# A change to a kernel

A Trainium2 kernel in raw Bass. Each change is traced through the code before it is run; then its result is given, and at the end why.

## The inputs

From the reference program:

~~~python
D_MODEL = 1024
BATCH = 1
SEQ = 512
DEPTH = 1
DEC_BATCH = 1
DEC_SEQ = 512
PAST_LEN = 128
GRID_W = 64
N_MIXERS = 3
EPS = 1e-6
NA_HEADS = 16
NA_HEAD_DIM = D_MODEL // NA_HEADS
NA_MAX_KH = 8
NA_KW = 16
POOL_WINDOWS = (2, 4, 8, 16)
POOL_GROUPS = 4
POOL_GROUP_DIM = D_MODEL // POOL_GROUPS
GLA_HEADS = 4
GLA_DK = D_MODEL // 2
GLA_DV = D_MODEL
GLA_HEAD_K = GLA_DK // GLA_HEADS
GLA_HEAD_V = GLA_DV // GLA_HEADS
GLA_GATE_RANK = 16
GLA_GATE_TAU = 16.0
GLA_CHUNK = 64
GLA_IN_WIDTH = 2 * GLA_DK + 2 * GLA_DV + 2 * GLA_GATE_RANK
N_EXPERTS = 16
EC_CAPACITY = 2
D_EXPERT = 2048
kernel_name = 'hybrid_bidir_encoder_na_pool_gla_ec'
_drawn_inputs = setup_inputs
def setup_inputs(seed: int = 0) -> dict:
    key = jax.random.key(seed)
    ks = jax.random.split(key, 24)
    n_a, n_b, n_c = _mixer_counts()
    nrm = jax.random.normal
    f32 = jnp.float32
    return {
        'x_prompt': nrm(ks[0], (BATCH, SEQ, D_MODEL), f32),
        'x_sample': nrm(ks[1], (DEC_BATCH, DEC_SEQ, D_MODEL), f32),
        'norm_mix_g': 1.0 + 0.02 * nrm(ks[2], (DEPTH, D_MODEL), f32),
        'norm_ffn_g': 1.0 + 0.02 * nrm(ks[3], (DEPTH, D_MODEL), f32),
        'final_norm_g': 1.0 + 0.02 * nrm(ks[4], (D_MODEL,), f32),
        'na_w_qkv': nrm(ks[5], (n_a, D_MODEL, 3 * D_MODEL), f32) * D_MODEL ** -0.5,
        'na_rpb': 0.02 * nrm(ks[6], (n_a, NA_HEADS, 2 * NA_MAX_KH - 1, 2 * NA_KW - 1), f32),
        'na_w_o': nrm(ks[7], (n_a, D_MODEL, D_MODEL), f32) * D_MODEL ** -0.5,
        'pool_w': nrm(ks[8], (n_b, POOL_GROUPS, POOL_GROUP_DIM, POOL_GROUP_DIM), f32) * POOL_GROUP_DIM ** -0.5,
        'pool_scale': 1.0 + 0.02 * nrm(ks[9], (n_b, D_MODEL), f32),
        'gla_w_in': nrm(ks[10], (n_c, D_MODEL, GLA_IN_WIDTH), f32) * D_MODEL ** -0.5,
        'gla_w_gate_f': nrm(ks[11], (n_c, GLA_GATE_RANK, GLA_DK), f32) * GLA_GATE_RANK ** -0.5,
        'gla_b_gate_f': 0.1 * nrm(ks[12], (n_c, GLA_DK), f32),
        'gla_w_gate_b': nrm(ks[13], (n_c, GLA_GATE_RANK, GLA_DK), f32) * GLA_GATE_RANK ** -0.5,
        'gla_b_gate_b': 0.1 * nrm(ks[14], (n_c, GLA_DK), f32),
        'gla_norm_g': 1.0 + 0.02 * nrm(ks[15], (n_c, GLA_DV), f32),
        'gla_w_o': nrm(ks[16], (n_c, GLA_DV, D_MODEL), f32) * GLA_DV ** -0.5,
        'router_w': nrm(ks[17], (DEPTH, D_MODEL, N_EXPERTS), f32) * D_MODEL ** -0.5,
        'moe_w_gate': nrm(ks[18], (DEPTH, N_EXPERTS, D_MODEL, D_EXPERT), f32) * D_MODEL ** -0.5,
        'moe_w_up': nrm(ks[19], (DEPTH, N_EXPERTS, D_MODEL, D_EXPERT), f32) * D_MODEL ** -0.5,
        'moe_w_down': nrm(ks[20], (DEPTH, N_EXPERTS, D_EXPERT, D_MODEL), f32) * D_EXPERT ** -0.5,
    }
def setup_inputs(seed=0):
    import zlib
    import numpy as np
    out = dict(_drawn_inputs(seed))
    spreads = {}
    factors = {'norm_mix_g': 5.91, 'norm_ffn_g': 3.479, 'final_norm_g': 2.87, 'na_rpb': 7.863}
    for name, (base, spread) in spreads.items():
        noise = np.random.default_rng([zlib.crc32(name.encode()), seed]).standard_normal(out[name].shape)
        drawn = base * np.exp(spread * noise) if base else spread * noise
        out[name] = __import__('jax').numpy.asarray(drawn.astype(out[name].dtype))
    for name, factor in factors.items():
        out[name] = (out[name] * factor).astype(out[name].dtype)
    return out
~~~

## The kernel

This version passes the check below. Parts that the changes do not touch are left out, as marked.

~~~python
import numpy as np
import concourse.bass as bass
from concourse import mybir
from contextlib import ExitStack
F32 = mybir.dt.float32
F32R = mybir.dt.float32r
U32 = mybir.dt.uint32
ALU = mybir.AluOpType
ACT = mybir.ActivationFunctionType
AX = mybir.AxisListType
P = 128
D = 1024
T = 512
TRUNKS = 2
GRID_W = 64
ROWS = T // GRID_W
KW = 16
KH = 8
HEADS = 16
HD = D // HEADS
E = 16
CAP = 2 * T // E
F = 2048
EPS = 1e-6
MASKED = -1e30
KC = D // P
TILES = T // P
QCOLS = GRID_W // TILES
WIN = 2 * P
WIN_COL = [min(max(QCOLS * i - KW // 2, 0), GRID_W - WIN // ROWS) for i in range(TILES)]
KIND = [0, 1, 1, 2]
PAIRED = 2
HALF_TILES = TILES // 2
GROUP = 4
GROUPS = HEADS // GROUP
GC = GROUP * HD
RAW_SLOTS = 8
SLOTS = 4
PAIR = 2048
HALF = F // 2
BANK = 512
LINE = 512
FRONT_Q = TRUNKS * GROUPS
GU_PAIRS = 8
# ... lines 45 to 55 left out
SLOT = {"pre": dict(q=0, k=1), "first": dict(v=2, q=3, k=0), "inner": dict(v=1, w=2, q=3, k=0), "last": dict(v=1, w=2, o=3)}
FRONT_PAIRS = TRUNKS * len(PAIRS)
ROUTER_BANKS = (2, 6)
NORM_BANKS = (2, 3, 6, 7)
FIRST_BANKS = (5, 2, 3, 6, 7, 4, 0, 1)
# ... lines 61 to 66 stand in the diff
    if g is None:
        return at
    return at + pre + {"first": 0, "inner": first + (g - 1) * inner, "last": first + (GROUPS - 2) * inner}[stage_name(g)]
def turn(b, g, job):
    jobs = STAGES["pre" if g is None else stage_name(g)]
    at = [n for n, _ in jobs].index(job)
    bank = jobs[at][1]
# ... lines 74 to 78 left out
HT_AFTER = 6
QUARTER = 32
# ... lines 81 to 86 stand in the diff
    wqkv_v = w_qkv.rearrange("(k p) n -> p k n", p=P)
    wo_v = w_o.rearrange("(k p) n -> p k n", p=P)
    with ExitStack() as ctx:
        def sb(name, shape, dt=F32):
            return ctx.enter_context(nc.sbuf_tensor(name, shape, dt))
        def sem(name):
            return ctx.enter_context(nc.semaphore(name))
        ident = sb("ident", [P, P])
        rw = sb("rw", [P, KC, QUARTER])
        adder = sb("adder", [P, E])
        aff = sb("aff", [P, TILES, 2, TRUNKS * E])
# ... lines 98 to 110 left out
        topv = sb("topv", [LISTS, CAP])
        topi = sb("topi", [LISTS, CAP], U32)
        topt_all = sb("topt", [P, 3, CAP], U32)
        gv_all = sb("gv", [P, 2, CAP])
        gi = sb("gi", [LISTS, 2, CAP])
        topt, gv = topt_all[0:LISTS, :, :], gv_all[0:LISTS, :, :]
        pick = topt_all[:, :, 0:TRUNKS * E].bitcast(F32)
        lows = topt_all[:, 0:2, TRUNKS * E:CAP].bitcast(F32)
# ... lines 119 to 124 stand in the diff
            ut_high = front.enter_context(nc.sbuf_tensor("ut_high", [P, KC * T], F32R, align_bytes=LINE))
            ut_rest = front.enter_context(nc.sbuf_tensor("ut_rest", [P, KC * T], F32R, align_bytes=LINE))
        xt_high, xt_rest = sb_line("xt_high", [P, D], F32R), sb_line("xt_rest", [P, D], F32R)
# ... lines 128 to 134 left out
        early = sb_line("early", [P, TILES * D])
        v = sb_line("v", [P, TILES, GC])
        grow = sb_line("grow", [P, D])
        with ExitStack() as attention:
            v_off = attention.enter_context(nc.sbuf_tensor("v_off", [P, TILES - 1, GC], F32, align_bytes=LINE))
            bias_sb = attention.enter_context(nc.sbuf_tensor("bias_sb", [P, 2, 3, WIN], F32, align_bytes=LINE))
            ot_high = attention.enter_context(nc.sbuf_tensor("ot_high", [P, 2, T], F32R, align_bytes=LINE))
            ot_rest = attention.enter_context(nc.sbuf_tensor("ot_rest", [P, 2, T], F32R, align_bytes=LINE))
# ... lines 143 to 145 left out
        kt = early[:, 2 * T:4 * T].rearrange("p (m t) -> p m t", m=2)
        bias_of = (bias_sb, early[:, 4 * T:4 * T + PAIRED * 3 * WIN].rearrange("p (a c k) -> p a c k", a=PAIRED, c=3))
        scores = [arena[:, r, :].rearrange("p (i k) -> p i k", i=TILES) for r in (3, 0)]
# ... lines 149 to 155 stand in the diff
        silu = xh[:, 1, :]
# ... lines 157 to 161 left out
        ps = ctx.enter_context(nc.psum_tensor("ps", [P, 8 * BANK], F32))
        def bank(b, n=1):
            return ps[:, b * BANK:(b + n) * BANK]
# ... lines 165 to 172 left out
        raw_in = [sem(f"raw_in{j}") for j in range(RAW_SLOTS)]
        voff_in = sem("voff_in")
        h_out = sem("h_out")
        u_out = sem("u_out")
        gathered = sem("gathered")
# ... lines 178 to 182 left out
        high_done = sem("high_done")
        rest_done = sem("rest_done")
        pair_used = sem("pair_used")
# ... lines 186 to 195 left out
        scaled = sem("scaled")
# ... lines 197 to 201 left out
        max_done = sem("max_done")
# ... lines 203 to 216 left out
        lg_step = sem("lg_step")
        lexp_done = sem("lexp_done")
        aff_done = sem("aff_done")
        afft_mm = sem("afft_mm")
        top_step = sem("top_step")
# ... lines 222 to 228 stand in the diff
        last_in = sem("last_in")
# ... lines 230 to 248 left out
        def wait_copied(eng, b, g, job):
            bank, before = turn(b, g, job)
            eng.wait_ge(free[bank], before + 1)
# ... lines 252 to 254 left out
        def head_count(b, g):
            return HEADS * b + GROUP * g
        @block.sync
        def _(sp):
# ... lines 259 to 262 left out
            def gate_up_rows(e, h, jj):
                rows_ = (w_gate, w_up)[jj % 2][bass.ds(e * D + (jj // 2) * 2 * P, 2 * P), h * HALF:(h + 1) * HALF]
                return rows_.rearrange("(k p) n -> p k n", p=P)
            def down_rows(e, h, jj):
                return w_down[bass.ds(e * F + h * HALF + jj * 2 * P, 2 * P), :].rearrange("(k p) n -> p k n", p=P)
            def load_pair(e, i, src):
                sp.wait_ge(rest_done, SLOTS * (body_q(e, i) - RAW_SLOTS // SLOTS) + i % SLOTS + 1)
                r = i % RAW_SLOTS
                sp.dma_start(raws[r].rearrange("p (k n) -> p k n", k=src.shape[1]), src).then_inc(raw_in[r], 16)
            def load_first(i):
                if i < SLOTS:
                    return load(FRONT_Q, i, gate_up_rows(0, 0, i))
                if i < SLOTS + 2:
                    sp.wait_ge(voff_in, 32 * TRUNKS * GROUPS)
                elif i == SLOTS + 2:
# ... lines 278 to 283 stand in the diff
                if n >= FRONT_PAIRS:
                    return load_first(n - FRONT_PAIRS)
                what, g = PAIRS[n % len(PAIRS)]
                if what == "w":
                    src = wo_v[:, 2 * g:2 * g + 2, :]
                else:
                    c = "qkv".index(what) * D + g * GC
                    src = wqkv_v[:, :, c:c + GC]
# ... lines 292 to 317 left out
            for b in range(TRUNKS):
# ... lines 319 to 333 left out
                load_bias(b, GROUPS, 1)
# ... lines 335 to 346 stand in the diff
                for n in (2 * c, 2 * c + 1):
                    i = 2 * (n % 2)
                    sp.dma_start(h_rows[c][:, i:i + 2, :], h_dram[2 * n * P:2 * (n + 1) * P, :].rearrange("(i p) d -> p i d", p=P)).then_inc(h_in[n], 16)
                for jj in (2 * c, 2 * c + 1):
                    load_pair(E - 1, GU_PAIRS + D_PAIRS + jj, down_rows(E - 1, 1, jj))
            for t in range(FIN_TILES):
                sp.wait_ge(fin_done, t + 1)
# ... lines 354 to 357 left out
        def _(pool):
# ... lines 359 to 365 left out
            for b in range(TRUNKS):
                if b:
                    pool.wait_ge(u_out, 32 * b)
                    pool.wait_ge(h_out, 16 * b)
                    pool.dma_start(*rows_of(xh, x, b)).then_inc(xh_in, 16)
                if b + 1 < TRUNKS:
                    pool.wait_ge(s_mm, HEADS * (b + 1))
                    for i in range(TILES):
# ... lines 374 to 379 stand in the diff
                pool.dma_start(src, out).then_inc(h_out, 16)
                pool.wait_ge(grow_in, 16)
                for i in range(TILES):
                    pool.wait_ge(scaled, TILES * b + i + 1)
                    nc.gpsimd.tensor_tensor(arena[:, i, :], arena[:, i, :], grow[:, :], ALU.mult).then_inc(xs_done, 1)
                    if i % 2:
                        pool.wait_ge(xs_done, TILES * b + i + 1)
                        out, src = rows_of(arena, u_dram, b, i - 1, i + 1)
# ... lines 388 to 399 stand in the diff
                    gather(e + 1)
                if e:
                    pool.wait_ge(scattered, 16 * e)
                    pool.sem_inc(ys_free, 1)
                pool.wait_ge(ys_done, e + 2)
                pool.indirect_dma_start(h_dram, bass.IndirectOffsetOnAxis(ap=rows[:, e:e + 1], axis=0), ys, None,
                                        compute_op=ALU.add).then_inc(scattered, 16)
# ... lines 407 to 413 left out
        def _(act):
            def high(q, j):
                act.wait_ge(raw_in[j], 16 * (q + 1))
                nc.scalar.copy(w_high[:, j, :], raw[:, j, :]).then_inc(high_done, 1)
# ... lines 418 to 422 left out
            def root(c):
                act.wait_ge(var_done, c + 2)
                cols = slice(TILES * c, TILES * (c + 1) if c < 3 * TRUNKS else TILES * c + 1)
# ... lines 426 to 448 left out
            def next_high(b, g, what, last_job, q):
                wait_full(act, b, g, last_job)
                high(q, SLOT["pre" if g is None else stage_name(g)][what])
# ... lines 452 to 478 left out
            def scale_h(b):
                act.wait_ge(rstd_done, b + 1)
                act.wait_ge(rt_used, TILES * (b + 1))
                for i in range(TILES):
                    at = TILES * (TRUNKS + b) + i
                    nc.scalar.activation(arena[:, i, :], xh[:, i, :], ACT.Copy, scale=rstd[:, at:at + 1]).then_inc(scaled, 1)
            def exp_logits(b):
                act.wait_ge(lg_step, 3 * (b + 1))
                nc.scalar.activation(lg[:, :, :], lg[:, :, :], ACT.Exp).then_inc(lexp_done, 1)
            def group(b, g):
                A = head_count(b, g)
                kind = stage_name(g)
# ... lines 491 to 503 stand in the diff
                    copy_pt(A, 1)
# ... lines 505 to 523 left out
                else:
# ... lines 525 to 527 left out
                    split_ot(A, g, 0)
# ... lines 529 to 535 stand in the diff
            first_root(0)
# ... lines 537 to 544 left out
            for b in range(TRUNKS):
# ... lines 546 to 556 left out
                for i in range(1, TILES - 1):
# ... lines 558 to 563 stand in the diff
                h_squares(b, TILES - 1)
                root(TRUNKS + b)
                copy_part(b, TILES - 1)
                if b + 1 == TRUNKS:
                    exp_logits(b)
# ... lines 569 to 587 stand in the diff
            def hidden_high(s):
                act.wait_ge(ht_mm, s + 1)
                nc.scalar.copy(ht_high[:, :], bank(6, 2)).then_inc(hth_done, 1)
            def result(e, used_by_down):
                act.wait_ge(pair_used, used_by_down)
                act.wait_ge(ys_free, e + 1)
                nc.scalar.activation(ys, bank(4, 2), ACT.Copy, scale=gate_w[:, bass.ds(e, 1)]).then_inc(ys_done, 1)
# ... lines 595 to 606 stand in the diff
            hidden_high(0)
            act.wait_ge(gate_done, TRUNKS)
# ... lines 609 to 646 left out
        def _(dve):
            def rest(q, j, r=None):
                dve.wait_ge(high_done, SLOTS * q + j + 1)
                nc.vector.tensor_tensor(w_rest[:, j, :], raws[j if r is None else r], w_high[:, j, :].bitcast(F32), ALU.subtract).then_inc(rest_done, 1)
# ... lines 651 to 749 left out
            def split_x(b):
                for kc in range(KC):
                    dve.wait_ge(uth_done, KC * b + kc + 1)
                    k = NORM_BANKS[kc % 4] if b else FIRST_BANKS[kc]
                    nc.vector.scalar_tensor_tensor(out=ut_rest[:, kc * T:(kc + 1) * T], in0=bank(k),
                                                   scalar=g_col[:, kc:kc + 1], in1=ut_high[:, kc * T:(kc + 1) * T].bitcast(F32),
                                                   op0=ALU.mult, op1=ALU.subtract).then_inc(utr_done, 1)
            def before_groups(b):
                copy_k(b, None, 0)
                rest(SLOTS * b + 1, 0)
                copy_k(b, None, 1)
            def group(b, g):
# ... lines 762 to 786 stand in the diff
                    rest(at, SLOT[kind]["v"])
# ... lines 788 to 801 left out
                    rest(at, SLOT[kind]["q"])
# ... lines 803 to 810 stand in the diff
                    biased(A, b, g, 3)
# ... lines 812 to 822 left out
                    if b + 1 < TRUNKS:
                        x_squares(b + 1, 3)
# ... lines 825 to 831 stand in the diff
                    add_out(b, g, "o", 5, 7)
# ... lines 833 to 836 left out
                        x_scale(b + 1, 2, 3)
# ... lines 838 to 843 stand in the diff
            rest(0, 0)
            split_x(0)
            for j in range(1, SLOTS):
                rest(0, j)
            before_groups(0)
# ... lines 849 to 854 stand in the diff
            for b in range(TRUNKS):
# ... lines 856 to 878 left out
                nc.vector.reciprocal(lstat[:, b, 2, :], lstat[:, b, 1, :]).then_inc(aff_done, 1)
                dve.wait_ge(aff_done, 3 * b + 2)
                nc.vector.tensor_tensor(aff[:, :, :, b * E:(b + 1) * E],
                                        lg[:, :, :].rearrange("p i (a n) -> p i a n", a=1).broadcast_to([P, TILES, 2, E]),
                                        lstat[:, b, 2, :].rearrange("p (i a n) -> p i a n", a=1, n=1).broadcast_to([P, TILES, 2, E]),
                                        ALU.mult).then_inc(aff_done, 1)
# ... lines 885 to 943 stand in the diff
                dve.wait_ge(hth_done, s + 1)
                nc.vector.tensor_tensor(ht_rest[:, :], bank(6, 2), ht_high[:, :].bitcast(F32), ALU.subtract).then_inc(htr_done, 1)
# ... lines 946 to 954 stand in the diff
            with dve.Fori(0, E - 1) as e:
                rests(e, AHEAD, HT_AFTER)
# ... lines 957 to 998 left out
        def _(pe):
# ... lines 1000 to 1048 left out
            def score(A, b, g, hh):
# ... lines 1050 to 1058 left out
                for i in range(HALF_TILES):
                    tile = HALF_TILES * half + i
                    lo = WIN_COL[tile] * ROWS
                    for a in range(PAIRED):
                        at, on = (HALF_TILES * a + i) * WIN, slice(a * HD, (a + 1) * HD)
# ... lines 1064 to 1073 left out
            def values(A, b, g, hh):
                p, half = hh // 2, hh % 2
                pe.wait_ge(pt_dve, A + hh + 1)
                pe.wait_ge(pt_act, A + hh + 1)
                if half == 0 and not (isinstance(A, int) and A + hh == 0):
                    pe.wait_ge(ot_done, 2 * (GROUPS * b + g) + p)
                if hh == 0:
# ... lines 1081 to 1086 stand in the diff
                    for c in range(2):
                        for a in range(PAIRED):
                            at, head = (HALF_TILES * a + i) * WIN + c * P, PAIRED * p + a
# ... lines 1090 to 1093 left out
            def group(b, g):
                A = head_count(b, g)
                kind = stage_name(g)
# ... lines 1097 to 1132 left out
                    project_t(b, g, "k1", n + 3)
# ... lines 1134 to 1139 stand in the diff
                    score(A, b, g, 3)
# ... lines 1141 to 1150 left out
                    pe.wait_ge(ot_done, 2 * (GROUPS * b + g + 1))
# ... lines 1152 to 1155 left out
                    turn_h(b, 1)
# ... lines 1157 to 1162 stand in the diff
                    project_out(b, g, "o", 7, 8, n + 2)
# ... lines 1164 to 1169 left out
                    quarter_logits(b, 3)
# ... lines 1171 to 1176 stand in the diff
                    if i >= 2:
                        pe.wait_ge((rt_act, rt_dve)[half], TILES * b + i - 1)
                    for kc in range(half * KC // 2, (half + 1) * KC // 2):
# ... lines 1180 to 1182 left out
            def quarter_logits(b, i):
                pe.wait_ge(rw_done, 3)
                pe.wait_ge(rt_act, TILES * b + i + 1)
                for step in range(KC // QUARTERS):
                    if step:
                        pe.wait_ge(rt_dve, TILES * b + i + 1)
                    for j in range(QUARTERS):
                        kc = QUARTERS * step + j
# ... lines 1191 to 1209 left out
            for i in range(TILES):
                pe.wait_ge(xe_done, i + 1)
                for kc in range(KC):
                    last = nc.tensor.transpose(bank(FIRST_BANKS[kc])[:, i * P:(i + 1) * P], early_t[:, i, kc * P:(kc + 1) * P], ident[:, :])
                    if i == TILES - 1:
                        last.then_inc(xt_front, 1)
# ... lines 1216 to 1237 stand in the diff
                    pe.wait_ge(htr_done, before)
                for kc in range(KC):
                    last = nc.tensor.transpose(bank(6, 2)[:, kc * P:(kc + 1) * P], xg[:, kc * P:(kc + 1) * P], ident[:, :])
                    if kc % (KC // 2) == KC // 2 - 1:
                        last.then_inc(xt_mm, 1)
            def gate_up(s, q_of, first=0, end=GU_PAIRS):
                for i in range(first, end):
                    j = i % SLOTS
                    pe.wait_ge(rest_done, SLOTS * q_of(i) + j + 1)
                    for k in range(2):
                        kc = 2 * (i // 2) + k
                        at = slice(kc * P, (kc + 1) * P)
                        last = products([(bank(2 * (i % 2) + n), xt_high[:, at], xt_rest[:, at], *w(j, k * HALF + n * BANK, BANK),
                                          kc == 0, kc == KC - 1) for n in range(2)])
                    last.then_inc(pair_used, 1)
            def down(s, h, q_of, lo, first=0, end=D_PAIRS, lhs=(ht_high, ht_rest)):
                pe.wait_ge(htr_done, s + 1)
                for i in range(lo + first, lo + end):
# ... lines 1256 to 1262 left out
                    last.then_inc(pair_used, 1)
            def hidden_t(s):
                pe.wait_ge(hid_done, s + 1)
                for c in range(HALF // P):
# ... lines 1267 to 1278 stand in the diff
                gate_up(2 * e + 1, at(0))
                rows_t(e + 1, 2 * e + 1)
                pe.wait_ge(ys_done, e + 1)
                down(2 * e, 0, at(0), 8)
                pe.wait_ge(xtr_done, e + 3)
# ... lines 1284 to 1343 left out
~~~

## The check

Each version is built for the chip and then run in the instruction-level simulator with its race detector on. The run must end, and the outputs must be finite and agree with the reference within bounds. A version can fail by a data race, a semaphore race, a deadlock, NaN or inf, wrong values, a read of memory that it has not written, or a refusal by the build. The simulator fills memory that was never written with NaN and refuses most reads of bytes that still belong to an earlier tile.

## Change 1, to the kernel above

~~~diff
--- before.py
+++ after.py
@@ -61,6 +61,8 @@
 K_BANK = 5
 def stage_name(g):
     return {0: "first", GROUPS - 1: "last"}.get(g, "inner") if isinstance(g, int) else "inner"
+def b_last(b, kind):
+    return b + 1 < TRUNKS or kind != "last"
 def jobs_before(b, g, bank):
     pre, first, inner, last = (sum(k == bank for _, k in STAGES[n]) for n in ("pre", "first", "inner", "last"))
     at = b * (pre + first + (GROUPS - 2) * inner + last)
@@ -81,6 +83,10 @@
 QUARTERS = P // QUARTER
 PART_AT = P
 LISTS = 2 * TRUNKS * E
+EARLY_BANK = 5
+LIST_BANKS = (4, 6)
+TABLE_BANKS = (4, 7)
+ROW_BANKS = (6, 4)
 def encoder_kernel(nc, x, g_mix, g_ffn_col, g_ffn, g_fin, w_qkv, bias, w_o, router_w, w_gate, w_up, w_down, identity, y):
     h_dram = nc.dram_tensor("h_rows", [TRUNKS * T, D], F32).ap()
     u_dram = nc.dram_tensor("u_rows", [TRUNKS * T, D], F32).ap()
@@ -119,6 +125,7 @@
         part_lg = gv_all[:, :, :].rearrange("p a s -> p (a s)")
         gate_w = sb("gate_w", [P, E])
         rows = sb("rows", [P, E], U32)
+        first_rows_at = sb("first_rows_at", [CAP, 1], U32)
         def sb_line(name, shape, dt=F32):
             return ctx.enter_context(nc.sbuf_tensor(name, shape, dt, align_bytes=LINE))
         with ExitStack() as front:
@@ -149,7 +156,10 @@
         pt = arena[:, 2, :]
         rt = (v[:, :, :].rearrange("p i n -> p (i n)"), arena[:, 1, :])
         squares_junk = arena[:, 3, :]
-        affw = v_off[0:LISTS, 0, :]
+        lists_at = 4 * T + PAIRED * 3 * WIN
+        affws = (early[0:LISTS, lists_at:lists_at + T // 2], v_off[0:LISTS, 0, :])
+        early_rows = bias_sb[0:CAP, :, :, :].rearrange("p a c k -> p (a c k)")[:, 0:D]
+        early_xt = v_off[:, 1:3, :].rearrange("p a n -> p (a n)")
         xg = xh[:, 0, :]
         raws = [raw[:, j, :] for j in range(SLOTS)] + [raw_more[:, 0, :], raw_more[:, 1, :],
                                                        early[:, 0:PAIR], early[:, PAIR:2 * PAIR]]
@@ -222,7 +232,13 @@
         top_done = sem("top_done")
         route_mm = sem("route_mm")
         route_done = sem("route_done")
+        first_done = sem("first_done")
         gate_done = sem("gate_done")
+        early_in = sem("early_in")
+        early_mm = sem("early_mm")
+        early_xt_done = sem("early_xt_done")
+        early_done = sem("early_done")
+        early_silu = sem("early_silu")
         xt_mm, xth_done, xtr_done = sem("xt_mm"), sem("xth_done"), sem("xtr_done")
         silu_done, hid_done = sem("silu_done"), sem("hid_done")
         ht_mm, hth_done, htr_done = sem("ht_mm"), sem("hth_done"), sem("htr_done")
@@ -278,6 +294,7 @@
                     sp.wait_ge(s_mm, HEADS * TRUNKS)
                 else:
                     sp.wait_ge(max_done, TILES * HEADS * TRUNKS)
+                    sp.wait_ge(top_done, 4)
                 src = gate_up_rows(0, 0, i)
                 sp.dma_start(raws[i].rearrange("p (k n) -> p k n", k=src.shape[1]), src).then_inc(raw_in[i], 16)
             def load_nth(n):
@@ -335,12 +352,15 @@
             def load_run(e, i, rows_of, of, h, count):
                 for jj in range(count):
                     load_pair(e, i + jj, rows_of(of, h, jj))
+            for r in range(GU_PAIRS):
+                sp.wait_ge(pair_used, r + 1)
+                src = gate_up_rows(0, 1, r)
+                sp.dma_start(raws[r].rearrange("p (k n) -> p k n", k=src.shape[1]), src).then_inc(raw_in[r], 16)
             with sp.Fori(0, E - 1) as e:
-                load_run(e, 0, gate_up_rows, e, 1, GU_PAIRS)
                 load_run(e, GU_PAIRS, down_rows, e, 0, D_PAIRS)
                 load_run(e, GU_PAIRS + D_PAIRS, gate_up_rows, e + 1, 0, GU_PAIRS)
                 load_run(e, 2 * GU_PAIRS + D_PAIRS, down_rows, e, 1, D_PAIRS)
-            load_run(E - 1, 0, gate_up_rows, E - 1, 1, GU_PAIRS)
+                load_run(e + 1, 0, gate_up_rows, e + 1, 1, GU_PAIRS)
             load_run(E - 1, GU_PAIRS, down_rows, E - 1, 0, D_PAIRS)
             sp.wait_ge(scattered, 16 * (E - 1))
             for c in range(TRUNKS):
@@ -374,6 +394,10 @@
                         if i == 2:
                             pool.wait_ge(max_done, TILES * HEADS * (b + 1))
                         pool.dma_start(early_t[:, i, :], x[(b + 1) * T + i * P:(b + 1) * T + (i + 1) * P, :]).then_inc(xe_in[b + 1][i], 16)
+                if b + 1 == TRUNKS:
+                    pool.wait_ge(route_done, 1)
+                    pool.wait_ge(max_done, TILES * (head_count(b, GROUPS - 1) + PAIRED))
+                    pool.indirect_dma_start(early_rows, None, u_dram[0:T, :], bass.IndirectOffsetOnAxis(ap=rows[0:CAP, 0:1], axis=0)).then_inc(early_in, 16)
                 for k in full:
                     pool.wait_ge(free[k], jobs_before(b + 1, None, k))
                 out, src = rows_of(xh, h_dram, b)
@@ -388,12 +412,16 @@
                         pool.dma_start(src, out).then_inc(u_out, 16)
             load_grow(g_fin)
             def gather(e):
+                if e == 0:
+                    pool.indirect_dma_start(xg[0:CAP, :], None, u_dram, bass.IndirectOffsetOnAxis(ap=first_rows_at[:, :], axis=0)).then_inc(gathered, 16)
+                    return
                 pool.indirect_dma_start(xg, None, u_dram, bass.IndirectOffsetOnAxis(ap=rows[:, e:e + 1], axis=0)).then_inc(gathered, 16)
             pool.sem_inc(ys_free, 1)
             pool.wait_ge(u_out, 32 * TRUNKS)
             pool.wait_ge(h_out, 16 * TRUNKS)
+            pool.wait_ge(first_done, 1)
+            gather(0)
             pool.wait_ge(route_done, TRUNKS)
-            gather(0)
             for e in range(E - 1):
                 if e + 1 < E:
                     pool.wait_ge(xt_mm, 2 * (e + 1))
@@ -491,13 +519,15 @@
                 at = SLOTS * b + g + 1
                 exponentials(A, 0)
                 act.wait_ge(full[K_BANK], jobs_before(b, g, K_BANK))
-                high(at, 1 if kind == "first" else 0)
+                if b_last(b, kind):
+                    high(at, 1 if kind == "first" else 0)
                 copy_v(b, g, 0)
                 exponentials(A, 1)
                 copy_v(b, g, 1)
                 shift_v(b, g)
                 copy_pt(A, 0)
-                next_high(b, g, "v", "v1", at)
+                if b_last(b, kind):
+                    next_high(b, g, "v", "v1", at)
                 if kind == "first":
                     exponentials(A, 2)
                     copy_q(b, g, 0)
@@ -529,7 +559,8 @@
                     copy_pt(A, 2)
                     copy_pt(A, 3)
                     split_ot(A, g, 1)
-                    next_high(b, g, "w", "w7", at)
+                    if b_last(b, kind):
+                        next_high(b, g, "w", "w7", at)
             act.sem_inc(ys_done, 1)
             nc.scalar.preload_act_table(ACT.Sqrt)
             x_squares(0, 0)
@@ -558,6 +589,9 @@
                     copy_part(b, i - 1)
                     copy_h(b, i)
                     h_squares(b, i)
+                    if i == 1 and b + 1 == TRUNKS:
+                        act.wait_ge(early_mm, 1)
+                        nc.scalar.copy(early_xt, bank(EARLY_BANK)).then_inc(early_xt_done, 1)
                 nc.scalar.preload_act_table(ACT.Sqrt)
                 copy_h(b, TILES - 1)
                 copy_part(b, TILES - 2)
@@ -569,19 +603,23 @@
                     scale_h(b)
                 if b + 1 < TRUNKS:
                     split_x(b + 1)
-                next_high(b, GROUPS - 1, "o", "o7", SLOTS * (b + 1))
+                if b + 1 < TRUNKS:
+                    next_high(b, GROUPS - 1, "o", "o7", SLOTS * (b + 1))
                 if b + 1 < TRUNKS:
                     exp_logits(b)
                     scale_h(b)
                     before_groups(b + 1)
             def step_silu(s, used_by_gate_up):
                 act.wait_ge(pair_used, used_by_gate_up)
+                if isinstance(s, int) and s == 0:
+                    nc.scalar.activation(silu[CAP:P, :], ps[0:CAP, 0:HALF], ACT.Silu).then_inc(silu_done, 1)
+                    return
                 nc.scalar.activation(silu, bank(0, 2), ACT.Silu).then_inc(silu_done, 1)
             def rows_high(e):
                 if isinstance(e, int) and e == 0:
                     for n in range(2):
                         act.wait_ge(xt_mm, n + 1)
-                        nc.scalar.copy(xt_high[:, n * BANK:(n + 1) * BANK], bank(6 + n)).then_inc(xth_done, 1)
+                        nc.scalar.copy(early_xt[:, n * WIN:(n + 1) * WIN], bank(ROW_BANKS[n])[:, 0:WIN]).then_inc(xth_done, 1)
                     return
                 act.wait_ge(xt_mm, 2 * (e + 1))
                 nc.scalar.copy(xt_high[:, :], bank(6, 2)).then_inc(xth_done, 1)
@@ -595,12 +633,17 @@
             def highs(e, lo, hi):
                 for i in range(lo, hi):
                     q, before = (FRONT_Q + i // SLOTS, 0) if e is None else (body_q(e, i), body_turn(e, i))
-                    act.wait_ge(pair_used, SLOTS * (q - FRONT_Q - 1) + i % SLOTS + 1)
+                    if not (isinstance(e, int) and e == 0 and i < SLOTS):
+                        act.wait_ge(pair_used, SLOTS * (q - FRONT_Q - 1) + i % SLOTS + 1)
                     act.wait_ge(raw_in[i % RAW_SLOTS], 16 * ((FRONT_Q if i % RAW_SLOTS < SLOTS else 0) + before + 1))
                     nc.scalar.copy(w_high[:, i % SLOTS, :], raws[i % RAW_SLOTS]).then_inc(high_done, 1)
             nc.scalar.preload_act_table(ACT.Silu)
+            act.wait_ge(early_done, 1)
+            act.wait_ge(h_out, 16 * TRUNKS)
+            act.wait_ge(scaled, TILES * TRUNKS)
+            nc.scalar.activation(silu[0:CAP, :], ps[CAP:P, 0:HALF], ACT.Silu).then_inc(early_silu, 1)
             rows_high(0)
-            highs(None, SLOTS, GU_PAIRS)
+            act.sem_inc(high_done, GU_PAIRS)
             highs(0, 0, 2)
             step_silu(0, GU_PAIRS - 1)
             highs(0, 2, HT_AFTER)
@@ -762,25 +805,46 @@
                 A = head_count(b, g)
                 kind = stage_name(g)
                 at = SLOTS * b + g + 1
+                picking = b if isinstance(g, int) and b + 1 == TRUNKS else 0
                 biased(A, b, g, 0)
                 normalise_rows(A, 0)
-                rest(at, 1 if kind == "first" else 0)
+                if picking and kind == "first":
+                    fill_lists(0)
+                if picking and kind == "last":
+                    best_eight(0, 6)
+                if b_last(b, kind):
+                    rest(at, 1 if kind == "first" else 0)
                 biased(A, b, g, 1)
                 normalise_rows(A, 1)
+                if picking and kind == "last":
+                    best_eight(0, 7)
+                    tables(0)
                 copy_pt(A, 0)
                 if kind == "first":
                     biased(A, b, g, 2)
                     rest(at, SLOT[kind]["v"])
+                    if picking:
+                        best_eight(0, 0)
                     normalise_rows(A, 2)
                     copy_pt(A, 1)
+                    if picking:
+                        best_eight(0, 1)
                     biased(A, b, g, 3)
                     normalise_rows(A, 3)
+                    if picking:
+                        best_eight(0, 2)
                     copy_k(b, g, 0)
                     split_ot(b, g, 0)
+                    if picking:
+                        best_eight(0, 3)
                     copy_pt(A, 2)
                     copy_pt(A, 3)
+                    if picking:
+                        best_eight(0, 4)
                     rest(at, SLOT[kind]["q"])
                     copy_k(b, g, 1)
+                    if picking:
+                        best_eight(0, 5)
                     split_ot(b, g, 1)
                 elif kind == "inner":
                     add_out(b, g, "w", 0, 1)
@@ -803,8 +867,11 @@
                     copy_k(b, g, 1)
                 else:
                     biased(A, b, g, 2)
+                    if picking:
+                        merge(0)
                     add_out(b, g, "w", 0, 1)
-                    rest(at, SLOT[kind]["v"])
+                    if b_last(b, kind):
+                        rest(at, SLOT[kind]["v"])
                     add_out(b, g, "w", 1, 2)
                     normalise_rows(A, 2)
                     copy_pt(A, 1)
@@ -825,7 +892,8 @@
                         mean_square(b + 1)
                     copy_h(b, 0)
                     add_out(b, g, "o", 3, 5)
-                    rest(at, SLOT[kind]["w"])
+                    if b_last(b, kind):
+                        rest(at, SLOT[kind]["w"])
                     copy_h(b, 1)
                     if b + 1 < TRUNKS:
                         one_over_rms(b + 1, True)
@@ -838,6 +906,50 @@
                     add_out(b, g, "o", 7, 8)
                     if b + 1 < TRUNKS:
                         x_scale(b + 1, 3, 4)
+            count = 0
+            n = TRUNKS * E
+            def link(instruction):
+                nonlocal count
+                count += 1
+                instruction.then_inc(top_step, 1)
+                dve.wait_ge(top_step, count)
+            def fill_lists(b):
+                dve.wait_ge(afft_mm, b + 1)
+                for h in range(2):
+                    half = slice(h * ROWS // 2, (h + 1) * ROWS // 2)
+                    link(nc.vector.tensor_copy(affws[b][h * n:(h + 1) * n, :].rearrange("e (r i c) -> e r i c", r=ROWS // 2, i=TILES),
+                                               bank(LIST_BANKS[b])[h * n:(h + 1) * n, :].rearrange("e (i c r) -> e r i c", i=TILES, r=ROWS)[:, half, :, :]))
+            def best_eight(b, k):
+                best = topv[:, 8 * k:8 * k + 8]
+                link(nc.vector.max(best, affws[b]))
+                link(nc.vector.max_index(topi[:, 8 * k:8 * k + 8], best, affws[b]))
+                if k + 1 < CAP // 8:
+                    link(nc.vector.match_replace(affws[b], best, affws[b], -1.0))
+            def tables(b):
+                link(nc.vector.tensor_scalar(topt[:, 0, :], topi[:, :], GRID_W - 1, ROWS.bit_length() - 1, ALU.bitwise_and, ALU.logical_shift_left))
+                link(nc.vector.tensor_scalar(topt[:, 1, :], topi[:, :], GRID_W.bit_length() - 1, None, ALU.logical_shift_right))
+                link(nc.vector.tensor_tensor(topt[:, 2, :], topt[:, 0, :], topt[:, 1, :], ALU.bitwise_or))
+                for table, src in ((gv, topv), (gi, topt[:, 2, :])):
+                    for h in range(2):
+                        lists = slice(h * n, (h + 1) * n)
+                        order = src[lists, :] if h == 0 else src[lists, ::-1]
+                        nc.vector.tensor_copy(table[lists, :, :], order.rearrange("e (a s) -> e a s", a=1).broadcast_to([n, 2, CAP])).then_inc(top_done, 1)
+            def merge(b):
+                dve.wait_ge(route_mm, b + 1)
+                merged = bank(TABLE_BANKS[b])[:, 0:4 * n].rearrange("p (k h n) -> p k h n", k=2, h=2)
+                (low_v, low_i), (high_v, high_i) = (lows[:, 0, :], lows[:, 1, :]), (merged[:, 0, 1, :], merged[:, 1, 1, :])
+                link(nc.vector.tensor_copy(lows[:, :, :], merged[:, :, 0, :]))
+                link(nc.vector.tensor_tensor(pick[:, 0, :], high_v, low_v, ALU.is_gt))
+                link(nc.vector.scalar_tensor_tensor(out=pick[:, 1, :], in0=high_i, scalar=float(ROWS // 2), in1=low_i, op0=ALU.add, op1=ALU.subtract))
+                link(nc.vector.tensor_tensor(pick[:, 2, :], pick[:, 0, :], pick[:, 1, :], ALU.mult))
+                if b:
+                    nc.vector.scalar_tensor_tensor(out=first_rows_at[:, :], in0=pick[0:CAP, 2, b * E:b * E + 1], scalar=float(b * T),
+                                                   in1=low_i[0:CAP, b * E:b * E + 1], op0=ALU.add, op1=ALU.add).then_inc(first_done, 1)
+                on, of = slice(b * CAP, (b + 1) * CAP), slice(b * E, (b + 1) * E)
+                nc.vector.scalar_tensor_tensor(out=rows[on, :], in0=pick[on, 2, of], scalar=float(b * T), in1=low_i[on, of],
+                                               op0=ALU.add, op1=ALU.add).then_inc(route_done, 1)
+                nc.vector.tensor_tensor(gate_w[on, :], high_v[on, of], low_v[on, of], ALU.max).then_inc(gate_done, 1)
+                dve.wait_ge(gate_done, b + 1)
             for i in (1, 3):
                 x_squares(0, i)
                 first_over_rms(i - 1)
@@ -849,6 +961,7 @@
             nc.vector.memset(rw[:, :, E:QUARTER], 0.0).then_inc(rw_done, 1)
             dve.wait_ge(const_in, 16 * 2)
             nc.vector.tensor_reduce(adder[:, :], ident[:, :].rearrange("p (j n) -> p n j", j=QUARTERS)[:, 0:E, :], AX.X, ALU.add).then_inc(rw_done, 1)
+            nc.vector.memset(aff[:, :, :, :], 0.0)
             dve.wait_ge(rw_in, 16 * 2)
             nc.vector.tensor_tensor(rw[:, :, 0:E], rw[:, :, 0:E], gf_col[:, :].rearrange("p (k a) -> p k a", a=1).broadcast_to([P, KC, E]),
                                     ALU.mult).then_inc(rw_done, 1)
@@ -885,59 +998,18 @@
                 dve.wait_ge(aff_done, 3 * b + 3)
                 if b + 1 < TRUNKS:
                     before_groups(b + 1)
-            count = 0
-            def link(instruction):
-                nonlocal count
-                count += 1
-                instruction.then_inc(top_step, 1)
-                dve.wait_ge(top_step, count)
-            dve.wait_ge(afft_mm, 1)
-            n = TRUNKS * E
-            for h in range(2):
-                half = slice(h * ROWS // 2, (h + 1) * ROWS // 2)
-                link(nc.vector.tensor_copy(affw[h * n:(h + 1) * n, :].rearrange("e (r i c) -> e r i c", r=ROWS // 2, i=TILES),
-                                           bank(0)[h * n:(h + 1) * n, :].rearrange("e (i c r) -> e r i c", i=TILES, r=ROWS)[:, half, :, :]))
+            fill_lists(1)
             for k in range(CAP // 8):
-                best = topv[:, 8 * k:8 * k + 8]
-                link(nc.vector.max(best, affw))
-                link(nc.vector.max_index(topi[:, 8 * k:8 * k + 8], best, affw))
-                if k + 1 < CAP // 8:
-                    link(nc.vector.match_replace(affw, best, affw, -1.0))
-            link(nc.vector.tensor_scalar(topt[:, 0, :], topi[:, :], GRID_W - 1, ROWS.bit_length() - 1, ALU.bitwise_and, ALU.logical_shift_left))
-            link(nc.vector.tensor_scalar(topt[:, 1, :], topi[:, :], GRID_W.bit_length() - 1, None, ALU.logical_shift_right))
-            link(nc.vector.tensor_tensor(topt[:, 2, :], topt[:, 0, :], topt[:, 1, :], ALU.bitwise_or))
-            for table, src in ((gv, topv), (gi, topt[:, 2, :])):
-                for h in range(2):
-                    lists = slice(h * n, (h + 1) * n)
-                    order = src[lists, :] if h == 0 else src[lists, ::-1]
-                    nc.vector.tensor_copy(table[lists, :, :], order.rearrange("e (a s) -> e a s", a=1).broadcast_to([n, 2, CAP])).then_inc(top_done, 1)
-            dve.wait_ge(route_mm, 1)
-            merged = bank(1)[:, 0:4 * n].rearrange("p (k h n) -> p k h n", k=2, h=2)
-            (low_v, low_i), (high_v, high_i) = (lows[:, 0, :], lows[:, 1, :]), (merged[:, 0, 1, :], merged[:, 1, 1, :])
-            link(nc.vector.tensor_copy(lows[:, :, :], merged[:, :, 0, :]))
-            link(nc.vector.tensor_tensor(pick[:, 0, :], high_v, low_v, ALU.is_gt))
-            link(nc.vector.scalar_tensor_tensor(out=pick[:, 1, :], in0=high_i, scalar=float(ROWS // 2), in1=low_i, op0=ALU.add, op1=ALU.subtract))
-            link(nc.vector.tensor_tensor(pick[:, 2, :], pick[:, 0, :], pick[:, 1, :], ALU.mult))
-            for b in range(TRUNKS):
-                on, of = slice(b * CAP, (b + 1) * CAP), slice(b * E, (b + 1) * E)
-                nc.vector.scalar_tensor_tensor(out=rows[on, :], in0=pick[on, 2, of], scalar=float(b * T), in1=low_i[on, of],
-                                               op0=ALU.add, op1=ALU.add).then_inc(route_done, 1)
-            for b in range(TRUNKS):
-                on, of = slice(b * CAP, (b + 1) * CAP), slice(b * E, (b + 1) * E)
-                nc.vector.tensor_tensor(gate_w[on, :], high_v[on, of], low_v[on, of], ALU.max).then_inc(gate_done, 1)
-            dve.wait_ge(gate_done, TRUNKS)
+                best_eight(1, k)
+            tables(1)
+            merge(1)
             def step_hidden(s):
                 if isinstance(s, int) and s == 0:
                     dve.wait_ge(pair_used, GU_PAIRS)
+                    dve.wait_ge(early_silu, 1)
                 dve.wait_ge(silu_done, s + 1)
                 nc.vector.tensor_tensor(hid, bank(2, 2), silu, ALU.mult).then_inc(hid_done, 1)
             def rows_rest(e):
-                if isinstance(e, int) and e == 0:
-                    for n in range(2):
-                        at = slice(n * BANK, (n + 1) * BANK)
-                        dve.wait_ge(xth_done, n + 1)
-                        nc.vector.tensor_tensor(xt_rest[:, at], bank(6 + n), xt_high[:, at].bitcast(F32), ALU.subtract).then_inc(xtr_done, 1)
-                    return
                 dve.wait_ge(xth_done, e + 2)
                 nc.vector.tensor_tensor(xt_rest[:, :], bank(6, 2), xt_high[:, :].bitcast(F32), ALU.subtract).then_inc(xtr_done, 1)
             def hidden_rest(s):
@@ -946,9 +1018,8 @@
             def rests(e, lo, hi):
                 for i in range(lo, hi):
                     rest(FRONT_Q + i // SLOTS if e is None else body_q(e, i), i % SLOTS, i % RAW_SLOTS)
-            rows_rest(0)
-            rest(FRONT_Q, SLOT["last"]["o"])
-            rests(None, SLOTS, GU_PAIRS)
+            dve.sem_inc(rest_done, GU_PAIRS)
+            dve.sem_inc(xtr_done, 2)
             rests(0, 0, 2)
             step_hidden(0)
             rests(0, 2, AHEAD)
@@ -1081,6 +1152,10 @@
                     wait_copied(pe, b, g, "v0")
                     wait_copied(pe, b, g, "v1")
                     pe.wait_ge(voff_in, 32 * (GROUPS * b + g + 1))
+                if isinstance(A, int) and A + hh == HEADS:
+                    pe.wait_ge(top_step, 2)
+                if isinstance(A, int) and A + hh == 2 * HEADS - GROUP:
+                    pe.wait_ge(gate_done, 1)
                 for i in range(HALF_TILES):
                     tile = HALF_TILES * half + i
                     row = WIN_COL[tile] * ROWS
@@ -1134,6 +1209,8 @@
                 else:
                     score(A, b, g, 2)
                     pe.wait_ge(ot_done, 2 * (GROUPS * b + g))
+                    if b + 1 == TRUNKS:
+                        turn_tables(0)
                     project_out(b, g, "w", 0, 2, n + 1)
                     values(A, b, g, 0)
                     turn_probabilities(A, 1)
@@ -1157,6 +1234,8 @@
                     project_out(b, g, "o", 5, 6, n + 2)
                     logits(b, 0)
                     project_out(b, g, "o", 6, 7, n + 2)
+                    if b + 1 == TRUNKS:
+                        turn_early_rows(b)
                     quarter_logits(b, 1)
                     turn_h(b, 2)
                     turn_h(b, 3, (0,))
@@ -1171,6 +1250,41 @@
                     if b + 1 < TRUNKS:
                         turn_x(b + 1, 2, KC)
                     logits(b, 3)
+            def turn_lists(b):
+                pe.wait_ge(aff_done, 3 * (b + 1))
+                for i in range(TILES):
+                    last = nc.tensor.transpose(bank(LIST_BANKS[b])[0:LISTS, i * P:(i + 1) * P], aff[:, i, :, :].rearrange("p h e -> p (h e)"), ident[:, :])
+                last.then_inc(afft_mm, 1)
+            def turn_tables(b):
+                pe.wait_ge(top_done, 4 * (b + 1))
+                for k, table in enumerate((gv, gi)):
+                    last = nc.tensor.transpose(bank(TABLE_BANKS[b])[:, k * LISTS:(k + 1) * LISTS], table[:, :, :].rearrange("e a s -> e (a s)"),
+                                               ident[0:LISTS, 0:LISTS])
+                last.then_inc(route_mm, 1)
+            def turn_early_rows(b):
+                pe.wait_ge(early_in, 16)
+                wait_copied(pe, b, GROUPS - 1, "o4")
+                for kc in range(KC):
+                    last = nc.tensor.transpose(bank(EARLY_BANK)[:, kc * CAP:(kc + 1) * CAP], early_rows[:, kc * P:(kc + 1) * P], ident[0:CAP, 0:CAP])
+                last.then_inc(early_mm, 1)
+            def whole_gate_up(kc, gate_at, up_at):
+                i, k = 2 * (kc // 2), kc % 2
+                lhs = early_xt[:, kc * CAP:(kc + 1) * CAP]
+                for n in range(2):
+                    cols = slice(k * HALF + n * BANK, k * HALF + (n + 1) * BANK)
+                    gate = nc.tensor.matmul(bank(n)[gate_at, :], lhs, raws[i][:, cols], start=kc == 0, stop=kc == KC - 1)
+                    up = nc.tensor.matmul(bank(2 + n)[up_at, :], lhs, raws[i + 1][:, cols], start=kc == 0, stop=kc == KC - 1)
+                return gate, up
+            def early_gate_up(kc):
+                for r in (2 * (kc // 2), 2 * (kc // 2) + 1):
+                    pe.wait_ge(raw_in[r], 16 * ((FRONT_Q if r < SLOTS else 0) + 1))
+                return whole_gate_up(kc, slice(CAP, P), slice(0, CAP))
+            def first_gate_up(first, end):
+                for kc in range(first, end):
+                    gate, up = whole_gate_up(kc, slice(0, CAP), slice(CAP, P))
+                    if kc % 2:
+                        gate.then_inc(pair_used, 1)
+                        up.then_inc(pair_used, 1)
             def turn_h(b, i, halves=(0, 1)):
                 for half in halves:
                     wait_copied(pe, b, GROUPS - 1, f"o{2 * i + half}")
@@ -1216,22 +1330,29 @@
             before_groups(0)
             for b in range(TRUNKS):
                 if b:
-                    pe.wait_ge(lg_step, 3 * b)
+                    turn_lists(0)
                 group(b, 0)
                 with pe.Fori(1, GROUPS - 1) as g:
                     group(b, g)
                 group(b, GROUPS - 1)
                 if b + 1 < TRUNKS:
                     before_groups(b + 1)
-            pe.wait_ge(aff_done, 3 * TRUNKS)
-            for i in range(TILES):
-                last = nc.tensor.transpose(bank(0)[0:LISTS, i * P:(i + 1) * P], aff[:, i, :, :].rearrange("p h e -> p (h e)"), ident[:, :])
-            last.then_inc(afft_mm, 1)
-            pe.wait_ge(top_done, 4)
-            for k, table in enumerate((gv, gi)):
-                last = nc.tensor.transpose(bank(1)[:, k * LISTS:(k + 1) * LISTS], table[:, :, :].rearrange("e a s -> e (a s)"),
-                                           ident[0:LISTS, 0:LISTS])
-            last.then_inc(route_mm, 1)
+            pe.wait_ge(early_xt_done, 1)
+            wait_copied(pe, TRUNKS - 1, GROUPS - 1, "o6")
+            wait_copied(pe, TRUNKS - 1, GROUPS - 1, "o7")
+            early_gate_up(0)
+            turn_lists(1)
+            for kc in range(1, KC):
+                _, last = early_gate_up(kc)
+            last.then_inc(early_done, 1)
+            turn_tables(1)
+            def first_rows():
+                pe.wait_ge(gathered, 16)
+                for kc in range(KC):
+                    n, at = kc // (KC // 2), kc % (KC // 2) * CAP
+                    last = nc.tensor.transpose(bank(ROW_BANKS[n])[:, at:at + CAP], xg[0:CAP, kc * P:(kc + 1) * P], ident[0:CAP, 0:CAP])
+                    if kc % (KC // 2) == KC // 2 - 1:
+                        last.then_inc(xt_mm, 1)
             def rows_t(e, before):
                 pe.wait_ge(gathered, 16 * (e + 1))
                 if before is not None:
@@ -1267,12 +1388,12 @@
                     last = nc.tensor.transpose(bank(6, 2)[:, c * P:(c + 1) * P], hid[:, c * P:(c + 1) * P], ident[:, :])
                 last.then_inc(ht_mm, 1)
             for _ in range(24):
-                nc.tensor.transpose(bank(2)[:, 0:P], ident[:, :], ident[:, :])
-            rows_t(0, None)
-            pe.wait_ge(xtr_done, 1)
-            gate_up(0, lambda i: FRONT_Q + i // SLOTS, 0, GU_PAIRS // 2)
-            pe.wait_ge(xtr_done, 2)
-            gate_up(0, lambda i: FRONT_Q + i // SLOTS, GU_PAIRS // 2, GU_PAIRS)
+                nc.tensor.transpose(bank(EARLY_BANK)[:, 0:P], ident[:, :], ident[:, :])
+            first_rows()
+            pe.wait_ge(xth_done, 1)
+            first_gate_up(0, KC // 2)
+            pe.wait_ge(xth_done, 2)
+            first_gate_up(KC // 2, KC)
             hidden_t(0)
             with pe.Fori(0, E - 1) as e:
                 at = lambda s: lambda i: body_q(e, s + i)
~~~

### Trace

**Step 1, the hunks in order.**
- Helper `b_last`; constants `EARLY_BANK` 5, `LIST_BANKS` (4,6), `TABLE_BANKS` (4,7), `ROW_BANKS` (6,4).
- New tensor `first_rows_at` [64,1]; views `affws` (in `early` and `v_off`), `early_rows` (in `bias_sb`), `early_xt` (in `v_off`).
- Six semaphores: `first_done`, `early_in`, `early_mm`, `early_xt_done`, `early_done`, `early_silu`.
- SP: an extra `top_done` wait; expert 0's second-half loads wait on `pair_used`; the body's loads rotate.
- Pool: an early gather of trunk 0 rows; `gather(0)` takes 64 rows.
- ACT: last-group highs dropped, an early copy, split silu, `high_done` bumped by 8.
- DVE: the top-k work becomes per trunk and is spread through trunk 1's groups; `aff` memset; `rest_done` +8, `xtr_done` +2.
- PE: lists and tables per trunk, fp32 gate/up for expert 0 straight from `raws`, bank waits in `values`.

**Step 2, views and sizes.** CAP = 2·512/16 = 64, LISTS = 64, n = 32. `lists_at` = 2048+2·3·256 = 3584, and 3584+256 = 3840 ≤ 4096, so the list lies inside `early`. The second bias buffer ends at 3584 and `kt` at 2048: no overlap. `early_rows` uses 1024 of 1536 columns; `early_xt` is 512 columns of `v_off` rows 1 and 2, while `affws[1]` is row 0. These are disjoint.

**Step 3, can list 0 be overwritten or clobber something?** `early_t` tile 3 covers 3072..4095 and held trunk 1's x. PE turns that x before `before_groups(1)`, then runs `turn_lists(0)`, whose `afft_mm` gates `fill_lists(0)`. Later `raws[7]` = `early[:, 2048:4096]` is loaded; for i = 7 SP now waits `top_done` 4, and `tables(0)` makes exactly four increments after the last `max_index`. That SP point already waited for all 128 of `max_done`, the last of which come after `tables(0)` in DVE order, so the added wait makes no cycle.

**Step 4, unwritten halves of `aff`.** `turn_lists(0)` transposes all 64 columns of each tile, while trunk 1's are not computed. `nc.vector.memset(aff[:, :, :, :], 0.0)` supplies zeros. It carries no increment, but later DVE instructions do, and the skill page on PSUM calls the VectorE queue strict FIFO; PE waits `aff_done` 3, many instructions and waits later. The removed `lg_step` wait is implied by `aff_done` 3, since `aff` is computed from the finished `lg`.

**Step 5, bank 4 in trunk 1.** Lists for trunk 0 land in bank 4 before `group(1,0)`. `values` with A = 16, hh = 0 waits `top_step` 2, the two copies of `fill_lists(0)`. Tables land there after `ot_done` 14 (seven groups done); `values` with A = 28 waits `gate_done` 1, set by the last PSUM read of `merge(0)`. The lines naming the bank of `values` are left out, so bank 4 cannot be confirmed, but these waits match that use.
Deadlock? DVE does `biased` 2, then waits `route_mm`; PE does score 2, `turn_tables(0)`, then `values` 0. `tables(0)` precedes `biased` 2 in DVE order. Every link goes forward.

**Step 6, the spread top-k.** `best_eight` 0..5 runs in the first group and 6, 7 in the last; k = 7 skips the replace. `picking` is 0 under the dynamic g, so the loop body is not affected and `count` remains exact. `gv_all` is also `part_lg`: ACT's trunk 1 partial copies follow PE's quarter logits, which follow `turn_tables(0)` on PE. `tables(1)` overwrites it after the trunk 1 logits and softmax. `lows` and `pick` are only rewritten after `gate_done`.

**Step 7, early gather.** Pool has waited `u_out` 32 at the top of b = 1, then `route_done` 1. `max_done` 4·(28+2) = 120 covers both halves of the first pair, hence the last `bias_sb` readers. `merge(0)` writes rows 0..63 with offset 0, matching `u_dram[0:T]`. PE waits `early_in` 16 and `o4`, then transposes eight [64,128] blocks into bank 5 with a 64×64 identity. ACT copies 512 columns to `early_xt`; `v_off` was last read by `values`, earlier on PE. Whether a later `o` job uses bank 5, or whether `load_bias(b, GROUPS, 1)` touches `bias_sb`, is in left-out lines.
ACT reaches this copy at i = 1 after `copy_part(b, 0)`, which PE's `logits(b, 0)` precedes the gather turn with; no cycle appears.

**Step 8, do banks 0 to 3 hold unread data when `early_gate_up(0)` starts before `aff_done` 6?** PE waits `o6` and `o7`; `turn_h` already waited the other `o` jobs. Its transposed halves are consumed before `quarter_logits(b, 3)`, which waits `rt_act` and `rt_dve`. The remaining question is the bank holding final logits, which the printed lines do not give. `ROUTER_BANKS` is (2,6), yet the bank pattern for double-buffered halves of `turn_h` fits 2, 3, 6, 7. This point stays open, with no printed failure.

**Step 9, accumulation.** Early gate goes to bank 0/1 partitions 64..127, early up to 2/3 partitions 0..63; the later pass takes the opposite halves. The skill page on PSUM says `first_mm` clears the bank only on the written quadrants, so neither start harms the other. `turn_lists(1)` between kc 0 and 1 writes bank 6. ACT reads quadrants 2 and 3 of banks 0/1 before `rows_high(0)`, which gates `first_gate_up`.
Silu: `silu[0:64]` from partitions 64..127, `silu[64:128]` from 0..63. Up is 0..63 for trunk 0 and 64..127 for trunk 1. The product pairs the right rows, and DVE waits both `early_silu` and `silu_done`.
`silu` sits in `xh`; ACT waits `h_out` 32 and `scaled` 8, and `early_done` covers PE's reads.

**Step 10, counts.** Removed highs: slots 0, v, w, o make 4, plus `highs(None, 4, 8)` 4, equal to `sem_inc` 8. Rests likewise 8. `xtr_done` 2, `xth_done` 2 (from `rows_high(0)`), `xt_mm` 2. `first_gate_up` gives two `pair_used` per odd kc: 2, 4, 6, 8. At 7 all gate matmuls have finished, as `step_silu(0, 7)` needs. SP's r = 0 load waits 1, after the kc = 1 gate, the last reader of `raws[0]`; r = 1 waits 2, after the up. Skipping `pair_used` for `highs(0, 0..3)` is covered: the old readers of `w_high` end before `early_done`. At i = 4 the wait is 9, met by the body's first pair. Both bare increments follow waits that show earlier copies finished, so no increment overtakes another.

**Step 11, weights and rows.** `raws[i]` is [p, k, 1024]; columns k·1024+n·512, with gate even and up odd, match `gate_up_rows`. `raw_in` is waited for all eight before use. `first_rows_at` holds trunk 1 rows on partitions 0..63; the duplicated tables (a = 2) put those values there, and offset 512 is added. `gather(0)` waits `first_done`; `gather(1)` needs `route_done` 2 and `xt_mm` 2. `rows_high(0)` overwrites `early_xt` after `xt_mm`, behind all early matmuls. Banks 6 and 4 are free then, since `gathered` follows `first_done`, which `merge(1)` raises after `fill_lists(1)` and the logits read in DVE order. Warm-up transposes into bank 5 follow `early_xt_done`.

**Step 12, forecast.** Every printed wait meets its count, and no cycle or misplaced row was found. The riskiest new access is the write of banks 0..3 by `early_gate_up(0)` before `aff_done` 6; `wait_copied(..., "o6")`, `"o7"` and the `rt` waits close it as far as is printed, with the logits bank unseen. The forecast is that it passes; a data race on a bank would be the alternative.

Verdict before the run: it passes the check (chance of passing: 73 in 100).

### Result

The version read memory that it had not written, or went out of bounds.

~~~text
RuntimeError: Attempt to read data for sbuf tensor xt_high (id: 33) accessed memory that's potentially conflicting with
  - ut_high (line 132, 
~~~

## Trying a fix

The message says that a read of `xt_high` met bytes still owned by `ut_high`, whose storage it reuses; line 132 belongs to `ut_high`. The change sends expert 0's first half through `early_xt`: `rows_high(0)` no longer writes `xt_high`, and `rows_rest(0)` becomes `dve.sem_inc(xtr_done, 2)`. But the body's `gate_up(2 * e + 1, at(0))` at e = 0 is expert 0's second half and still reads `xt_high` and `xt_rest`; their first writers serve expert 1. Both need all 128 rows per block: trunk 0 in columns 0 to 63, trunk 1 in 64 to 127. Trunk 0's rows must be split before `rows_high(0)` overwrites `early_xt`, trunk 1's after it. Splitting beside those two copies keeps the early fp32 path; real increments replace the bare 2.

~~~diff
--- before.py
+++ after.py
@@ -161,4 +161,7 @@
         early_rows = bias_sb[0:CAP, :, :, :].rearrange("p a c k -> p (a c k)")[:, 0:D]
         early_xt = v_off[:, 1:3, :].rearrange("p a n -> p (a n)")
+        early_blocks = early_xt.rearrange("p (k s) -> p k s", k=KC)
+        def trunk_cols(xt, b):
+            return xt[:, :].rearrange("p (k b s) -> p k b s", k=KC, b=TRUNKS)[:, :, b, :]
         xg = xh[:, 0, :]
         raws = [raw[:, j, :] for j in range(SLOTS)] + [raw_more[:, 0, :], raw_more[:, 1, :],
@@ -593,4 +596,5 @@
                         act.wait_ge(early_mm, 1)
                         nc.scalar.copy(early_xt, bank(EARLY_BANK)).then_inc(early_xt_done, 1)
+                        nc.scalar.copy(trunk_cols(xt_high, 0), bank(EARLY_BANK).rearrange("p (k s) -> p k s", k=KC)).then_inc(early_xt_done, 1)
                 nc.scalar.preload_act_table(ACT.Sqrt)
                 copy_h(b, TILES - 1)
@@ -618,7 +622,10 @@
             def rows_high(e):
                 if isinstance(e, int) and e == 0:
+                    act.wait_ge(xtr_done, 1)
                     for n in range(2):
                         act.wait_ge(xt_mm, n + 1)
                         nc.scalar.copy(early_xt[:, n * WIN:(n + 1) * WIN], bank(ROW_BANKS[n])[:, 0:WIN]).then_inc(xth_done, 1)
+                    act.wait_ge(xth_done, 2)
+                    nc.scalar.copy(trunk_cols(xt_high, 1), early_blocks).then_inc(early_xt_done, 1)
                     return
                 act.wait_ge(xt_mm, 2 * (e + 1))
@@ -999,4 +1006,6 @@
                 if b + 1 < TRUNKS:
                     before_groups(b + 1)
+            dve.wait_ge(early_xt_done, 2)
+            nc.vector.tensor_tensor(trunk_cols(xt_rest, 0), early_blocks, trunk_cols(xt_high, 0).bitcast(F32), ALU.subtract).then_inc(xtr_done, 1)
             fill_lists(1)
             for k in range(CAP // 8):
@@ -1020,5 +1029,6 @@
                     rest(FRONT_Q + i // SLOTS if e is None else body_q(e, i), i % SLOTS, i % RAW_SLOTS)
             dve.sem_inc(rest_done, GU_PAIRS)
-            dve.sem_inc(xtr_done, 2)
+            dve.wait_ge(early_xt_done, 3)
+            nc.vector.tensor_tensor(trunk_cols(xt_rest, 1), early_blocks, trunk_cols(xt_high, 1).bitcast(F32), ALU.subtract).then_inc(xtr_done, 1)
             rests(0, 0, 2)
             step_hidden(0)
@@ -1338,5 +1348,5 @@
                 if b + 1 < TRUNKS:
                     before_groups(b + 1)
-            pe.wait_ge(early_xt_done, 1)
+            pe.wait_ge(early_xt_done, 2)
             wait_copied(pe, TRUNKS - 1, GROUPS - 1, "o6")
             wait_copied(pe, TRUNKS - 1, GROUPS - 1, "o7")
@@ -1395,4 +1405,5 @@
             pe.wait_ge(xth_done, 2)
             first_gate_up(KC // 2, KC)
+            pe.wait_ge(xtr_done, 2)
             hidden_t(0)
             with pe.Fori(0, E - 1) as e:
~~~

Both halves of `xt_high` and `xt_rest` are now written before the body, and `xtr_done` still totals 2 there, so later counts hold. `early_mm` puts the early write of `xt_high` after PE's last projections from `ut_high`. `early_xt_done` reaches 2, then 3, with each waiter ordered. No new tensor is allocated. The remaining risk is in unseen lines: another user of that storage or bank 5, or a second fault that the first one hid. Chance of passing: 73 in 100.

The patched version failed with a data race.

~~~text
RaceCondition: Single-core race (core 0)
READ(ut_high) without proper synchronization with prior op WRITE(xt_high) which is Activation instruction #304, but this READ is only synchronized with Activation instructions through #301.
Prior Instruction I-1181 : ACT TensorCopy out=[dt.float32r@xt_high_set:[[1024, 128], [128, 8], [1, 64]]] in=[dt.float32@ps_set+2560:[[4096, 128], [1, 512]]]  update:S[early_xt_done]++1
Current Instruction I-5446 :  PE Matmult wait:S[free0]>=39 out=[dt.float32@ps_set:[[4096, 128], [1, 512]]] in=[dt.float32r@w_high_set+6656:[[8192, 128], [1, 512]], dt.float32r@ut_high_set+384:[[4096, 128], [1, 128]]] start_tensor_calc=True stop_tensor_calc=False tile_size=(128, 128) tile_position=(0, 0) 
~~~

### A second try, on top of the first

The run shows the first cause still standing, but its patch fell short: trunk 0's copy to `xt_high` came too early. I-1181 is that copy, from bank 5 (2560 = 5·512). I-5446 is a PE matmul into bank 0 reading `ut_high` from column 384, tile 3, with `w_high` at 6656 = 3·2048+512: slot 3, second half. `SLOT` gives slot 3 to `o`, so this is likely job `o7`, with the last group's outputs in `ut_high`, although the projections are over. `early_mm` comes before it on PE, so it orders nothing here. `early_done` comes after `o7`. Behind it ACT can fill the trunk 0 columns from `early_xt`, which still holds those rows, and DVE can split them before `rows_high(0)` overwrites them, held by the existing `xtr_done` wait.

~~~diff
--- before.py
+++ after.py
@@ -596,5 +596,4 @@
                         act.wait_ge(early_mm, 1)
                         nc.scalar.copy(early_xt, bank(EARLY_BANK)).then_inc(early_xt_done, 1)
-                        nc.scalar.copy(trunk_cols(xt_high, 0), bank(EARLY_BANK).rearrange("p (k s) -> p k s", k=KC)).then_inc(early_xt_done, 1)
                 nc.scalar.preload_act_table(ACT.Sqrt)
                 copy_h(b, TILES - 1)
@@ -650,4 +649,6 @@
             act.wait_ge(scaled, TILES * TRUNKS)
             nc.scalar.activation(silu[0:CAP, :], ps[CAP:P, 0:HALF], ACT.Silu).then_inc(early_silu, 1)
+            act.wait_ge(early_xt_done, 1)
+            nc.scalar.copy(trunk_cols(xt_high, 0), early_blocks).then_inc(early_xt_done, 1)
             rows_high(0)
             act.sem_inc(high_done, GU_PAIRS)
@@ -1006,6 +1007,4 @@
                 if b + 1 < TRUNKS:
                     before_groups(b + 1)
-            dve.wait_ge(early_xt_done, 2)
-            nc.vector.tensor_tensor(trunk_cols(xt_rest, 0), early_blocks, trunk_cols(xt_high, 0).bitcast(F32), ALU.subtract).then_inc(xtr_done, 1)
             fill_lists(1)
             for k in range(CAP // 8):
@@ -1029,4 +1028,6 @@
                     rest(FRONT_Q + i // SLOTS if e is None else body_q(e, i), i % SLOTS, i % RAW_SLOTS)
             dve.sem_inc(rest_done, GU_PAIRS)
+            dve.wait_ge(early_xt_done, 2)
+            nc.vector.tensor_tensor(trunk_cols(xt_rest, 0), early_blocks, trunk_cols(xt_high, 0).bitcast(F32), ALU.subtract).then_inc(xtr_done, 1)
             dve.wait_ge(early_xt_done, 3)
             nc.vector.tensor_tensor(trunk_cols(xt_rest, 1), early_blocks, trunk_cols(xt_high, 1).bitcast(F32), ALU.subtract).then_inc(xtr_done, 1)
@@ -1348,5 +1349,5 @@
                 if b + 1 < TRUNKS:
                     before_groups(b + 1)
-            pe.wait_ge(early_xt_done, 2)
+            pe.wait_ge(early_xt_done, 1)
             wait_copied(pe, TRUNKS - 1, GROUPS - 1, "o6")
             wait_copied(pe, TRUNKS - 1, GROUPS - 1, "o7")
~~~

`xt_high` and `xt_rest` are now first written behind `early_done`, which PE raises after every output projection. ACT signals 2 before it waits for `xtr_done` 1, and DVE reaches its subtraction after `merge(1)`, which needs nothing from ACT's later copies, so no cycle arises. PE's wait returns to 1, since bank 5 has one reader again. A fault hidden behind this one, in the body or in unseen storage, remains the main risk. Chance of passing: 77 in 100.

The patched version passed the check.

The pass bears out both writers and the later place for trunk 0's copy, though not on a chip. It cures the fault. `rows_high(0)` now waits for DVE's first subtraction, which must read `early_xt` before it is overwritten. No run tested `pe.wait_ge(xtr_done, 2)` alone. The first forecast, "after PE's last projections from `ut_high`", was false: a later matmul still read `ut_high`. The printed `project_out(b, g, "o", 7, 8, n + 2)` stands after `turn_early_rows(b)` on PE; only its operands are in left-out lines. `o7` is inferred as well. The check reports no other fault.

## Why change 1 failed

The check refuses most reads of bytes that still belong to an earlier tile; before the change, `rows_high(0)` and `rows_rest(0)` filled both tensors first. The second rule is the race detector's: a write to reused storage must be ordered after the old tensor's last read. Only the first try broke it. By the code a chip would be harmed too: nothing puts expert 0's rows there, so the second half would multiply old bytes (not run).

The trace in hindsight. The forecast in step 12 was false. Step 10 left the gap: "`xtr_done` 2, `xth_done` 2 (from `rows_high(0)`)". These counts hold, but the step never asked which data `xtr_done` announces. Step 11 came closest: "`rows_high(0)` overwrites `early_xt`" was noted, without asking who then writes `xt_high`.

The printed code showed it. The deleted branch wrote `xt_rest[:, at]`, the replaced copy wrote `xt_high`, and the unchanged kernel line `gate_up(2 * e + 1, at(0))` stands before `rows_t(e + 1, 2 * e + 1)`, while `gate_up` itself reads both tensors. Step 1 listed "`xtr_done` +2", but no later step followed that line to its readers.

Step 8 named a possible conflict over banks 0 to 3 and left it open. The patched version keeps those lines and passes the check, so it is no fault there.

To carry over. When a change replaces a producer with a bare semaphore increment, list every remaining reader of the buffer it wrote, including the first trip of a later loop, and find another writer before each. Matching counts say nothing about the data. Before moving that writer earlier, find the last read of the storage it reuses.
